# A change to a kernel

A Trainium2 kernel in raw Bass. Each change is traced through the code before it is run; then its result is given, and at the end why.

## The inputs

From the reference program:

~~~python
D_MODEL = 1024
BATCH = 1
SEQ = 512
DEPTH = 2
DEC_BATCH = 8
DEC_SEQ = 4
PAST_LEN = 4096
PAGE_SIZE = 128
MIX_WIDTH = D_MODEL
H_GLA = 4
DV_GLA = (MIX_WIDTH // 2) // H_GLA
DK_GLA = DV_GLA // 2
GATE_RANK = 16
GATE_TEMP = 16.0
H_RET = 4
DK_RET = (MIX_WIDTH // 2) // H_RET
DV_RET = DK_RET
D_FF = ((8 * D_MODEL // 3 + 127) // 128) * 128
CHUNK = 64
ROPE_BASE = 10000.0
EPS = 1e-6
PROJ_SIZES = (H_GLA * DK_GLA, H_GLA * DK_GLA, H_GLA * DV_GLA, H_GLA * DV_GLA, GATE_RANK,
              H_RET * DK_RET, H_RET * DK_RET, H_RET * DV_RET, H_RET * DV_RET)
PROJ_COLS = sum(PROJ_SIZES)
kernel_name = "hymba_gla_retnet_macaron_step"
_drawn_inputs = setup_inputs
def setup_inputs(seed: int = 0) -> dict:
    key = jax.random.key(seed)
    ks = jax.random.split(key, 16)
    f = jnp.float32
    nrm = lambda k, shape, s: jax.random.normal(k, shape, f) * s
    return {
        "x_prompt": nrm(ks[0], (BATCH, SEQ, D_MODEL), 1.0),
        "x_sample": nrm(ks[1], (DEC_BATCH, DEC_SEQ, D_MODEL), 1.0),
        "state_gla": nrm(ks[2], (DEPTH, DEC_BATCH, H_GLA, DK_GLA, DV_GLA), 2.0),
        "state_ret": nrm(ks[3], (DEPTH, DEC_BATCH, H_RET, DK_RET, DV_RET), 2.0),
        "norm_g": 1.0 + nrm(ks[4], (DEPTH, 6, D_MODEL), 0.05),
        "w1_gu": nrm(ks[5], (DEPTH, D_MODEL, 2 * D_FF), D_MODEL ** -0.5),
        "w1_down": nrm(ks[6], (DEPTH, D_FF, D_MODEL), D_FF ** -0.5),
        "w2_gu": nrm(ks[7], (DEPTH, D_MODEL, 2 * D_FF), D_MODEL ** -0.5),
        "w2_down": nrm(ks[8], (DEPTH, D_FF, D_MODEL), D_FF ** -0.5),
        "w_in": nrm(ks[9], (DEPTH, D_MODEL, PROJ_COLS), D_MODEL ** -0.5),
        "w_a2": nrm(ks[10], (DEPTH, GATE_RANK, H_GLA * DK_GLA), GATE_RANK ** -0.5),
        "b_a": nrm(ks[11], (DEPTH, H_GLA * DK_GLA), 0.1),
        "gn_gla": 1.0 + nrm(ks[12], (DEPTH, H_GLA * DV_GLA), 0.05),
        "gn_ret": 1.0 + nrm(ks[13], (DEPTH, H_RET * DV_RET), 0.05),
        "w_out": nrm(ks[14], (DEPTH, MIX_WIDTH, D_MODEL), MIX_WIDTH ** -0.5),
    }
def setup_inputs(seed=0):
    import zlib
    import numpy as np
    out = dict(_drawn_inputs(seed))
    spreads = {}
    factors = {}
    for name, (base, spread) in spreads.items():
        noise = np.random.default_rng([zlib.crc32(name.encode()), seed]).standard_normal(out[name].shape)
        drawn = base * np.exp(spread * noise) if base else spread * noise
        out[name] = __import__('jax').numpy.asarray(drawn.astype(out[name].dtype))
    for name, factor in factors.items():
        out[name] = (out[name] * factor).astype(out[name].dtype)
    return out
~~~

## The kernel

This version passes the check below. Parts that the changes do not touch are left out, as marked.

~~~python
from contextlib import ExitStack
import concourse.bass as bass
from concourse import mybir
F32 = mybir.dt.float32
F32R = mybir.dt.float32r
U8 = mybir.dt.uint8
ALU = mybir.AluOpType
ACT = mybir.ActivationFunctionType
# ... lines 9 to 14 stand in the diff
UNIT_KT = 8
CH = 128
LEVELS = (64, 32, 16, 8, 4, 2, 1)
X_PARTS = 4
class Signal:
    def __init__(self, sem, per_layer):
        self.sem, self.per = sem, per_layer
# ... lines 22 to 31 left out
def trunk_kernel(nc, x_prompt, x_sample, state_gla, state_ret, norm_g, w1_gu, w1_down, w2_gu, w2_down,
                 w_in, w_a2, b_a, gn_gla, gn_ret, w_out, consts, masks,
                 y_prompt, y_sample, gla_p, ret_p, gla_s, ret_s, gammas):
    DEPTH, NS, HG, DKG, DV = state_gla.shape
    HR, DKR = state_ret.shape[2:4]
    TP, D = x_prompt.shape[1:]
    DS = x_sample.shape[1]
    TS = NS * DS
    T = TP + TS
    HALF = T // 2
    KD = D // P
    FF = w1_down.shape[1]
    KF = FF // P
    GR = w_a2.shape[1]
    NCH = TP // CH
    HA = HG + HR
# ... lines 48 to 54 stand in the diff
    V_RET = V_GLA + DEPTH * HG
    V_BA = V_RET + DEPTH * HR
    NV = V_BA + DEPTH * QT
    GLA_V = 2 * HG * DKG
    GLA_G = GLA_V + HG * DV
    A_LO = GLA_G + HG * DV
    RET_Q = A_LO + GR
    RET_K = RET_Q + HR * DKR
    RET_V = RET_K + HR * DKR
    RET_G = RET_V + HR * DV
    IN_GROUPS = (("qk_a", 0), ("q_r", RET_Q), ("k_r", RET_K), ("v_a", GLA_V), ("v_r", RET_V),
# ... lines 66 to 75 stand in the diff
    STEPS = ["q", "k"] + list(range(NL))
    STEP_SLOTS = [6, 8, 10, 12, 14, 15, 16, 17, 18, 19]
# ... lines 78 to 82 left out
    DIAG_SLOT = STEP_SLOTS[-1] + 1
    ROT0 = 1 + UNITS
# ... lines 85 to 91 stand in the diff
                  ("rest of out", S), ("back", S))
    HALF_STEPS = {"out": ("squares", "root"), "scores": ("scores", "state")}
    TAIL_HALF_STEPS = (("back", 0), ("squares", 1), ("turn", 2), ("root", 1), ("scores", 2), ("back", 1), ("state", 2),
                       ("turn", 3), ("squares", 2), ("root", 2), ("scores", 3), ("back", 2), ("state", 3), ("turn", S),
                       ("scores", S), ("squares", 3), ("root", 3), ("back", 3), ("squares", S), ("root", S),
                       ("back", S))
    WARM_UP, WARM_POST, WARM_NORM, WARM_STEP = 7, (7, 0, 6), 2, 1
    assert NCH == 4
    BANK0 = (4, 4, 0, 4, 0)
    BACK_BANKS = ((2, 3), (5, 7), (1, 3), (5, 7), (1, 3))
    UPDATE_ORDER = tuple(range(HG, HA)) + tuple(range(HG))
    with ExitStack() as ctx:
        def sb(name, shape, dt=F32):
            return ctx.enter_context(nc.sbuf_tensor(name, shape, dt))
        def sem(name):
            return ctx.enter_context(nc.semaphore(name))
        def sig(name, per_layer):
            return Signal(sem(name), per_layer)
# ... lines 110 to 119 left out
        cst = sb("cst", [P, consts.shape[1]])
# ... lines 121 to 123 left out
        sq = sb("sq", [P, 2, T])
        tmp = sb("tmp", [P, 2, T])
        vecs = sb("vecs", [P, NV])
# ... lines 127 to 132 stand in the diff
            ("ret_state", [P, HR, NS, DV], F32), ("gla_state", [P, QT, NS, DV], F32),
            ("v_tok_s", [TS, HA, P], F32), ("k_tok_s", [TS, HR * P + QT * P], F32))
        sb("xs_place", [P, 2 * KD * T])
        h_hi, h_lo = overlay(("h_hi", [P, KF, T], F32R), ("h_lo", [P, KF, T], F32R))
        x_tok, vec_rows, mask_rows = overlay(("x_tok", [P, NCH + 1, D], F32), ("vec_rows", [P, P], F32),
                                             ("mask_rows", [P, masks.shape[1]], F32))
        y_tok, = overlay(("y_tok", [P, NCH + 1, D], F32))
        (qk_a, b_cum, e_buf, k_lvl, _, q_dec, k_dec, v_t, g_t, q_r, k_r, a_gla, a_gla_s, a_ret_s,
         w_a2_sb) = overlay(
# ... lines 142 to 146 left out
            ("g_t", [P, HA, T], F32),
# ... lines 148 to 154 stand in the diff
            ("a_ret", [P, HR, CH], F32),
            ("s_gla", [P, 2, QT, DV], F32), ("s_ret", [P, 2, HR, DV], F32),
# ... lines 157 to 168 left out
        ps = ctx.enter_context(nc.psum_tensor("ps", [P, 8, 512], F32))
        def pair(i):
            return ps[:, 2 * i:2 * i + 2, 0:HALF]
        def halves(ap):
            return ap.rearrange("p (a t) -> p a t", a=2)
# ... lines 174 to 176 left out
        ident, ones, eps = c("ident"), c("ones"), c("eps")
        cos, sin = c("cos"), c("sin")
        def gain(l, n, k):
            return vecs[:, bass.ds(l * (NN * KD) + (n * KD + k), 1)]
# ... lines 181 to 187 stand in the diff
        hi_split = sem("hi_split")
# ... lines 189 to 195 stand in the diff
        y_sq, y_read = sig("y_sq", 3 * KD), sig("y_read", 3 * KD)
        acc_step = sig("acc_step", 3 * (KD - 2))
        post_sum, post_log, post_ready = sig("post_sum", 3), sig("post_log", 3), sig("post_ready", 3)
        x_ready = sig("x_ready", 3 * KD)
# ... lines 200 to 203 left out
        in_read = sig("in_read", NIN)
# ... lines 205 to 211 left out
        NSTEP = NCH + 1
        turned, v_tok_ready, k_tok_ready = sig("turned", NSTEP), sig("v_tok_ready", NSTEP), sig("k_tok_ready", NSTEP)
        qd_ready, q_zeroed, q_masked = sig("qd_ready", NCH - 1), sig("q_zeroed", 1), sig("q_masked", 1)
# ... lines 215 to 221 stand in the diff
        oh_ready, ol_ready = sig("oh_ready", HA), sig("ol_ready", HA)
# ... lines 223 to 227 left out
        def wait(eng, signal, l, i):
            eng.wait_ge(signal.sem, signal.at(l, i))
# ... lines 230 to 233 left out
        UNIT_ORDER = tuple((u, half) for u in range(UNITS) for half in range(2))
        PAIR_ORDER = ((0, 0), (1, 0), (0, 1), (1, 1)) + UNIT_ORDER[4:]
# ... lines 236 to 243 stand in the diff
            eng.wait_ge(loaded, LOADS)
        YD = KD // 2
        W = YD * P
# ... lines 247 to 263 stand in the diff
                    .then_inc(x_loaded[i], 16)
            def unit(g, u, rows, kt):
                sp.wait_ge(split_ready[split_slot(u, 1)], 2 * g + (u // 2 + 1))
                sp.sem_inc(units_issued, 1)
                sp.dma_start(raw[:, u, 0:kt, :], rows.rearrange("(k p) m -> p k m", p=P)).then_inc(raw_ready[u], 16)
            def k_parts(g, w, l, cols, kts):
                k0 = 0
                for u in range(UNITS):
                    unit(g, u, w[l, k0 * P:(k0 + kts[u]) * P, cols], kts[u])
                    k0 += kts[u]
            def ffn(l, f, w_gu, w_down):
                with sp.Fori(0, UP_GROUPS) as i:
                    for u in range(UNITS):
                        unit(l * GROUPS + UP[f] + i, u, w_gu[l, :, bass.ds(i * (2 * P) + (u // 2 * P + u % 2 * FF), P)], KD)
                with sp.Fori(0, DOWN_GROUPS) as m:
# ... lines 279 to 288 stand in the diff
                ffn(l, 1, w2_gu, w2_down)
            y_rows, y_parts = y_prompt[0].rearrange("(c p) d -> p c d", p=P), NCH // 2
            for sem_, n, dst, src in ((y_copied, NCH, y_rows[:, :, 0:W], y_tok[:, 0:NCH, 0:W]),
# ... lines 292 to 294 left out
                sp.wait_ge(sem_, n)
                sp.dma_start(dst, src).then_inc(stored, 16)
            sp.wait_ge(y_copied, NCH + y_parts + 1)
# ... lines 298 to 301 left out
        def _(pool):
# ... lines 303 to 305 left out
            def group(g, kts, order=UNIT_ORDER):
                for i, (u, half) in enumerate(order):
                    _, k0, n = half_units(kts[u])[half]
                    s = split_slot(u, half)
                    pool.wait_ge(hi_split, g * (2 * UNITS) + (i + 1))
                    pool.tensor_tensor(w_lo[:, s, 0:n, :], raw[:, u, k0:k0 + n, :], w_hi[:, s, 0:n, :].bitcast(F32),
                                       ALU.subtract).then_inc(split_ready[s], 1)
# ... lines 313 to 329 left out
            with pool.Fori(0, DEPTH) as l:
                for f in range(2):
                    group(l * GROUPS + UP[f], FULL_KT, PAIR_ORDER)
                    with pool.Fori(1, UP_GROUPS) as i:
                        group(l * GROUPS + UP[f] + i, FULL_KT)
# ... lines 335 to 343 stand in the diff
        @block.tensor
        def _(pe):
            for s in range(SPLIT_SLOTS):
                pe.sem_inc(split_used[s], 1)
            def wait_split(g, u, half):
                pe.wait_ge(split_ready[split_slot(u, half)], 2 * g + (u // 2 + 3))
            def products(s, k, hi, lo, kx, bank, start, stop):
                for n, (w, v) in enumerate(((w_hi, hi), (w_hi, lo), (w_lo, hi))):
                    for a in range(2):
                        mm = pe.matmul(ps[:, bank + a, 0:HALF], w[:, s, k, :], v[:, kx, a * HALF:(a + 1) * HALF],
                                       start=(start and n == 0), stop=(stop and n == 2))
                return mm
            def unit(g, u, kt, hi, lo, k0, bank, first, last, before_k=None):
                for half, h0, n in half_units(kt):
                    s = split_slot(u, half)
                    wait_split(g, u, half)
                    for k in range(n):
                        if before_k:
                            before_k(k0 + h0 + k)
                        mm = products(s, k, hi, lo, k0 + h0 + k, bank, first and h0 + k == 0, last and h0 + k == kt - 1)
                    mm.then_inc(split_used[s], 1)
            def keep_clock_up(n):
                for _ in range(n):
                    pe.matmul(ps[:, 6, 0:2 * P], ones, cst[:, 0:2 * P], start=True, stop=True)
            def pre_stats(l, q):
                wait(pe, xsq_step, l, q * (KD - 1) + KD - 2)
# ... lines 370 to 393 stand in the diff
                unit(g0, 3, KD, xs_hi, xs_lo, 0, 6, True, True)
                with pe.Fori(1, UP_GROUPS) as i:
                    for par in range(2):
                        pe.wait_ge(up_scaled.sem, l * up_scaled.per + i * 2 + (f * KF + par - 1))
                        up_chunk(g0 + i, par)
                wait(pe, up_scaled, l, f * KF + KF - 2)
                def down_tile(m, par, before_k=None):
                    k0 = 0
                    for u in range(UNITS):
                        unit(l * GROUPS + DOWN[f] + m, u, DOWN_KT[u], h_hi, h_lo, k0, 2 * par, u == 0, u == UNITS - 1,
                             before_k=before_k)
                        k0 += DOWN_KT[u]
                down_tile(0, 0, before_k=lambda k: wait(pe, h_ready, l, f * KF + k))
                down_tile(1, 1)
                with pe.Fori(1, DOWN_GROUPS // 2) as i:
                    for par in range(2):
                        pe.wait_ge(y_read.sem, l * y_read.per + i * 2 + (2 * f * KD + par - 1))
                        down_tile(i * 2 + par, par)
                post_stats(l, 2 * f)
            def post_stats(l, q):
# ... lines 414 to 417 left out
                for a in range(2):
                    mm = pe.matmul(ps[:, 4 + a, 0:HALF], ones, sq[:, (KD - 1) % 2, a * HALF:(a + 1) * HALF], start=False,
                                   stop=True)
                mm.then_inc(post_sum.sem, 1)
# ... lines 422 to 438 stand in the diff
                wait(pe, prod_ready, l, 2 + n)
# ... lines 440 to 443 left out
                for c_ in range(NCH):
                    for hh in range(QT):
                        at = (c_ % 2 * QT + hh) * CH
                        mm = pe.matmul(ps[:, 4 + 2 * (n % 2) + c_ // 2, at:at + CH].rearrange("p (a t) -> p a t", a=2),
# ... lines 448 to 595 left out
            def out_projection(l):
                for m in range(KD):
                    if m >= 2:
                        wait(pe, y_read, l, KD + m - 2)
                    unit(l * GROUPS + (WOUT + m // UNITS), m % UNITS, KD, o_hi, o_lo, 0, 2 * (m % 2), True, True,
                         before_k=(lambda k: wait(pe, ol_ready, l, k)) if m == 0 else None)
# ... lines 602 to 605 left out
            pe.wait_ge(loaded, LOADS)
            pe.transpose(ps[:, 5, 0:NV], vec_rows[0:NV, :], ident[0:NV, 0:NV]).then_inc(vec_turned, 1)
            for d in range(KD):
                mm = pe.transpose(ps[:, 4, d * TS:(d + 1) * TS], x_tok[0:TS, NCH, d * P:(d + 1) * P], ident[0:TS, 0:TS])
            mm.then_inc(x_turned, 1)
            for d in range(KD):
                if d % (KD // X_PARTS) == 0:
                    pe.wait_ge(x_loaded[d // (KD // X_PARTS)], 16)
                if d >= 4:
                    pe.wait_ge(x_ready.sem, d - 2)
                for c_ in range(NCH):
                    mm = pe.transpose(ps[:, d % 4, c_ * P:(c_ + 1) * P], x_tok[:, c_, d * P:(d + 1) * P], ident)
# ... lines 618 to 632 stand in the diff
                        n = SCORE_SLOT[t]
# ... lines 634 to 645 left out
            for d in range(KD):
                pe.wait_ge(x_ready.sem, DEPTH * x_ready.per + (X0 - KD + d + 1))
                for c_ in range(NCH):
                    mm = pe.transpose(ps[:, 2 * c_ + d // YD, d % YD * P:(d % YD + 1) * P],
                                      x[:, d, c_ * P:(c_ + 1) * P], ident)
                if d % YD == YD - 1:
                    mm.then_inc(y_turned, 1)
            pe.wait_ge(y_copied, 2)
            for d in range(KD):
                mm = pe.transpose(ps[0:TS, 2 * (d // YD), d % YD * P:(d % YD + 1) * P], x[:, d, TP:T], ident)
# ... lines 656 to 664 stand in the diff
                wait(act, log_sig, l, q)
                act.activation(dst, dst, ACT.Exp, scale=-0.5).then_inc(ready_sig.sem, 1)
            def split_high(g, u, kts, halves_of=(0, 1)):
                for half in halves_of:
                    if half == 0:
                        act.wait_ge(raw_ready[u], g * 16 + 16)
                    _, k0, n = half_units(kts[u])[half]
                    s = split_slot(u, half)
                    act.wait_ge(split_used[s], 2 * g + (u // 2 + 1))
# ... lines 674 to 699 stand in the diff
                for par in range(2):
                    at = l * gate_scaled.per + i * 2 + (f * KF + par + 1)
                    act.wait_ge(gate_scaled.sem, at)
                    act.activation(tmp[:, 0, :], tmp[:, 0, :], ACT.Silu).then_inc(gate_silu.sem, 1)
                    act.wait_ge(h_prod.sem, at)
                    act.activation(h_hi[:, bass.ds(i * 2 + par, 1), :], tmp[:, 0:1, :], ACT.Copy).then_inc(hh_ready.sem, 1)
# ... lines 706 to 737 stand in the diff
                    if m >= 2:
                        wait(act, acc_step, l, q * (KD - 2) + max(m - 2, 1) - 1)
                    act.activation(halves(sq[:, m % 2, :]), pair(m % 2), ACT.Square).then_inc(y_sq.sem, 1)
                    act.activation(halves(y_tile(q, m)), pair(m % 2), ACT.Copy).then_inc(y_read.sem, 1)
# ... lines 742 to 758 left out
            def act_step(l, kind, c_):
# ... lines 760 to 772 left out
                elif kind == "squares":
                    wait(act, o_ready, l, c_)
                    for a in range(2):
# ... lines 776 to 784 stand in the diff
                        .then_inc(states_stored, 16)
                    act.dma_start(ret_p[l, 0].rearrange("h k v -> k h v"), s_ret[:, c_ % 2, :, :])\
                        .then_inc(states_stored, 16)
            def store_sample_state(l, i):
# ... lines 789 to 793 left out
                elif h % 2:
# ... lines 795 to 813 stand in the diff
                    o = act.activation(halves(e_buf[:, q, :]), pair(2 + q), ACT.Abs,
                                       bias=vecs[:, bass.ds(l * QT + (V_BA + q), 1)])
                o.then_inc(z_abs.sem, 1)
                wait(act, z_abs, l, 0)
                act.activation(e_buf[:, :, :], e_buf[:, :, :], ACT.Exp, scale=-1.0).then_inc(z_exp.sem, 1)
                wait(act, z_exp, l, 0)
                act.activation(e_buf[:, :, :], e_buf[:, :, :], ACT.Ln, bias=ones[:, 0:1]).then_inc(z_ln.sem, 1)
                for t in range(SCAN_SLOT, NIN):
# ... lines 822 to 824 left out
                    if t in DIFF_SLOT:
# ... lines 826 to 830 left out
                        else:
                            n = 0 if s == "k" else 1 + s
# ... lines 833 to 838 stand in the diff
                    if t in IN_SLOT_STEPS:
# ... lines 840 to 845 stand in the diff
                        .then_inc(states_loaded, 16)
# ... lines 847 to 852 left out
                for h in range(HA):
                    act.activation(o_hi[:, h, :], v_t[:, h, :], ACT.Copy).then_inc(oh_ready.sem, 1)
# ... lines 855 to 869 left out
        def _(dve):
            def pre_low(l, q, k):
                wait(dve, xh_ready, l, q * KD + k)
                dve.scalar_tensor_tensor(out=xs_lo[:, k, :], in0=x[:, k, :], scalar=gain(l, 2 * q, k),
                                         in1=xs_hi[:, k, :].bitcast(F32), op0=ALU.mult, op1=ALU.subtract)\
                   .then_inc(xs_ready.sem, 1)
            def add_x_squares(l, q):
                for k in range(1, KD):
                    wait(dve, xsq_ready, l, q * KD + k)
                    if k > 1:
                        wait(dve, xsq_step, l, q * (KD - 1) + k - 2)
                    dve.tensor_tensor(x_sq[:, 0, :], x_sq[:, 0, :], x_sq[:, k, :], ALU.add).then_inc(xsq_step.sem, 1)
# ... lines 882 to 907 left out
            def residual(l, q, pre=None):
                wait(dve, post_ready, l, q)
                def scale_y(k):
                    dve.tensor_tensor(y_tile(q, k), y_tile(q, k), acc[:, :], ALU.mult).then_inc(y_scaled.sem, 1)
                scale_y(0)
                for k in range(KD):
# ... lines 914 to 932 stand in the diff
                i += {"v_r": HG, "g_r": HG}.get(kind, 0)
                scale = DKG ** -0.5 if kind == "qk_a" and i < QT else 1.0
                dve.scalar_tensor_tensor(out=halves(out[:, i, :]), in0=src, scalar=scale, in1=r, op0=ALU.mult,
                                         op1=ALU.mult).then_inc(in_read.sem, 1)
            def rotate(l, n):
                buf, scale = (q_r, 1.0) if n < HR else (k_r, DKR ** -0.5)
# ... lines 939 to 1072 left out
            def sum_squares(l, c_):
                n = TS if c_ == S else CH
                wait(dve, o_sq, l, c_)
                if c_:
                    wait(dve, o_normed, l, c_ - 1)
                dve.tensor_reduce(rms[0:n, 0, :], sq[0:n, :, 0:4 * DV].rearrange("p a (h v) -> p a h v", v=DV), AX.X,
                                  ALU.add).then_inc(o_ms.sem, 1)
# ... lines 1080 to 1087 stand in the diff
                    o = dve.tensor_tensor(o_tok[0:n, 4 * a:4 * a + 4, :],
                                          ps[0:n, BANK0[c_] + 2 * a, :].rearrange("p (h v) -> p h v", v=DV),
                                          rms[0:n, 0, 4 * a:4 * a + 4].rearrange("p (h v) -> p h v", v=1)
                                          .broadcast_to([n, 4, DV]), ALU.mult)
                o.then_inc(o_normed.sem, 1)
# ... lines 1093 to 1141 left out
            dve.wait_ge(loaded, LOADS)
            dve.wait_ge(x_turned, 1)
            dve.tensor_copy(x[:, :, TP:T], ps[:, 4, 0:KD * TS].rearrange("p (d t) -> p d t", t=TS)).then_inc(x_ready.sem, 1)
# ... lines 1145 to 1161 stand in the diff
                        take_scores(l, TAKE_SLOT[t])
# ... lines 1163 to 1207 left out
                for m in range(KD):
                    add_squares(l, 1, m)
# ... lines 1210 to 1220 stand in the diff
            dve.wait_ge(y_turned, 3)
            dve.tensor_copy(y_tok[0:TS, NCH, W:2 * W], ps[0:TS, 2, :]).then_inc(y_copied_dve, 1)
# ... lines 1223 to 1226 left out
def _tables(np, HR, DKR, TP, NS, DS):
    TS = NS * DS
    T = TP + TS
# ... lines 1230 to 1236 left out
    half = DKR // 2
# ... lines 1238 to 1264 left out
    return tab, np.concatenate(parts, 1).astype(np.float32), [float(g) for g in gam]
def kernel(**inputs):
# ... lines 1267 to 1273 left out
    DEPTH, NS, HG, DKG, DV = given["state_gla"].shape
    HR, DKR = given["state_ret"].shape[2:4]
    B, TP, D = given["x_prompt"].shape
    DS = given["x_sample"].shape[1]
# ... lines 1278 to 1283 left out
    for i, shape in enumerate(outs):
# ... lines 1285 to 1288 left out
~~~

## The check

Each version is built for the chip and then run in the instruction-level simulator with its race detector on. The run must end, and the outputs must be finite and agree with the reference within bounds. A version can fail by a data race, a semaphore race, a deadlock, NaN or inf, wrong values, a read of memory that it has not written, or a refusal by the build. The simulator fills memory that was never written with NaN and refuses most reads of bytes that still belong to an earlier tile. The race detector takes semaphore waits and drains, with what follows from them, as order. Queue order serves between TensorE's matmuls and transposes, except in the row-tile case below; on another engine it does not order a compute instruction's write after an earlier compute instruction's read, whatever the distance. It also counts as data races, when nothing orders them, two engines on one PSUM bank and 32-partition quadrant, reads included; two matmuls from different row tiles of one tiling mode into one bank and quadrant; and two Pool instructions in which different Q7 cores both read or both write the same 16 partitions, the cores being counted from each operand's start partition. A wait on an engine's compute instruction covers its earlier compute instructions. Most reads of SBUF or PSUM bytes last written under another tensor's name are refused, padding included.

## Change 1, to the kernel above

~~~diff
--- before.py
+++ after.py
@@ -9,6 +9,7 @@
 AX = mybir.AxisListType
 P = 128
 EPS = 1e-6
+LN_EXP = "natural_log_exp_and_others"
 GATE_TEMP = 16.0
 SPLIT_SLOTS = 4
 UNITS = 4
@@ -48,7 +49,6 @@
     QT = HG * DKG // P
     NN = norm_g.shape[1]
     DOWN_KT = [(KF + UNITS - 1 - u) // UNITS for u in range(UNITS)]
-    ALO_KT = [KD // UNITS] * UNITS
     FULL_KT = [KD] * UNITS
     cc, _ = const_layout(HR, T, TS, NS)
     V_GLA = DEPTH * NN * KD
@@ -66,10 +66,10 @@
                  ("g_a", GLA_G), ("g_r", RET_G))
     NIN = 1 + UNITS * len(IN_GROUPS)
     UP_GROUPS, DOWN_GROUPS, OUT_GROUPS = KF // 2, KD, KD // UNITS
-    UP = (0, UP_GROUPS + DOWN_GROUPS + 1 + len(IN_GROUPS) + OUT_GROUPS)
+    UP = (0, UP_GROUPS + DOWN_GROUPS + len(IN_GROUPS) + OUT_GROUPS)
     DOWN = (UP[0] + UP_GROUPS, UP[1] + UP_GROUPS)
     WIN = DOWN[0] + DOWN_GROUPS
-    WOUT = WIN + 1 + len(IN_GROUPS)
+    WOUT = WIN + len(IN_GROUPS)
     GROUPS = DOWN[1] + DOWN_GROUPS
     NL = len(LEVELS)
     SCAN_SLOT = 5
@@ -85,7 +85,8 @@
     V_LAST = 5 * UNITS
     G0 = V_LAST + 1
     S = NCH
-    IN_BANK = [0, 2, 4] + [2 * ((t + 1) % 2) for t in range(3, NIN)]
+    IN_ORDER = (1, 2, 3, 0) + tuple(range(4, NIN))
+    IN_BANK = [6, 0, 2, 4] + [2 * (t % 2) for t in range(4, NIN)]
     IN_SLOT_STEPS = {23: ("turn", 0), 24: ("scores", 0), 25: ("out", 0), 27: ("turn", 1), 28: ("scores", 1)}
     TAIL_STEPS = (("back", 0), ("out", 1), ("turn", 2), ("scores", 2), ("back", 1), ("turn", 3), ("out", 2),
                   ("scores", 3), ("back", 2), ("turn", S), ("out", 3), ("scores", S), ("out", S), ("back", 3),
@@ -127,6 +128,8 @@
         half_gain = sb("half_gain", [P, DEPTH * NN * KD])
         chunk_decay = sb("chunk_decay", [P, QT, NCH + NS])
         rms = sb("rms", [P, 2, HA])
+        a_raw = sb("a_raw", [P, KD, GR])
+        a_w = sb("a_w", [P, KD, 2 * GR], F32R)
         xs_hi, xs_lo = overlay(("xs_hi", [P, KD, T], F32R), ("xs_lo", [P, KD, T], F32R))
         y, = overlay(("y", [P, KD, T], F32))
         ret_state, gla_state, v_tok_s, k_tok_s = overlay(
@@ -148,7 +151,7 @@
             ("q_r", [P, HR, T], F32), ("k_r", [P, HR, T], F32),
             ("a_gla", [P, 2, NCH, 2, CH], F32),
             ("a_gla_s", [TS, 2, 2, TS], F32), ("a_ret_s", [TS, HR, TS], F32),
-            ("w_a2_sb", [GR, QT * P], F32))
+            ("w_a2_sb", [2 * GR, QT * P], F32))
         v_tok, k_tok, a_ret, s_gla, s_ret, o_tok = overlay(
             ("v_tok", [P, 2, HA, P], F32),
             ("k_tok", [P, HR * P + QT * P], F32),
@@ -181,7 +184,7 @@
         def post_gain(l, q, k):
             table = vecs if q == 1 else half_gain
             return table[:, bass.ds(l * (NN * KD) + ((2 * q + 1) * KD + k), 1)]
-        tables_loaded, x_loaded = sem("tables_loaded"), [sem(f"x_loaded{i}") for i in range(X_PARTS)]
+        tables_loaded, masks_loaded, x_loaded = sem("tables_loaded"), sem("masks_loaded"), [sem(f"x_loaded{i}") for i in range(X_PARTS)]
         loaded, vec_turned, vec_ready = sem("loaded"), sem("vec_turned"), sem("vec_ready")
         raw_ready = [sem(f"raw_ready{i}") for i in range(UNITS)]
         units_issued, mask_begun, sample_begun = sem("units_issued"), sem("mask_begun"), sem("sample_begun")
@@ -189,7 +192,8 @@
         split_ready = [sem(f"split_ready{i}") for i in range(SPLIT_SLOTS)]
         split_used = [sem(f"split_used{i}") for i in range(SPLIT_SLOTS)]
         x_turned = sem("x_turned")
-        w_a2_loaded = sem("w_a2_loaded")
+        w_a2_loaded, a_loaded = sem("w_a2_loaded"), sem("a_loaded")
+        a_high, a_split, a_done = sig("a_high", 1), sig("a_split", 1), sig("a_done", 1)
         xh_ready, xs_ready = sig("xh_ready", 3 * KD), sig("xs_ready", 3 * KD)
         xsq_ready, xsq_step, pre_sum = sig("xsq_ready", 3 * KD), sig("xsq_step", 3 * (KD - 1)), sig("pre_sum", 3)
         pre_log, pre_ready = sig("pre_log", 3), sig("pre_ready", 3)
@@ -215,7 +219,7 @@
         ret_scores, a_ret_ready = sig("ret_scores", NSTEP), sig("a_ret_ready", NSTEP)
         state_delta, state_ready = sig("state_delta", NCH), sig("state_ready", NCH)
         o_ready, o_sq, o_ms = sig("o_ready", NSTEP), sig("o_sq", NSTEP), sig("o_ms", NSTEP)
-        o_root, o_rms, o_normed = sig("o_root", NSTEP), sig("o_rms", NSTEP), sig("o_normed", NSTEP)
+        o_log, o_root, o_normed = sig("o_log", NSTEP), sig("o_root", NSTEP), sig("o_normed", NSTEP)
         o_turned, o_gated = sig("o_turned", NSTEP), sig("o_gated", NSTEP)
         v_masked, s_delta, s_updated = sig("v_masked", HA), sig("s_delta", HA), sig("s_updated", HA)
         states_stored, states_loaded = sem("states_stored"), sem("states_loaded")
@@ -236,8 +240,7 @@
         def wait_unit(eng, g, u):
             eng.wait_ge(split_used[split_slot(u, 1)], 2 * g + (u // 2 + 2))
         def wait_in_tile(eng, l, t):
-            j, u = ((t - 1) // UNITS + 1, (t - 1) % UNITS) if t else (0, UNITS - 1)
-            wait_unit(eng, l * GROUPS + (WIN + j), u)
+            wait_unit(eng, l * GROUPS + (WIN + (t - 1) // UNITS), (t - 1) % UNITS)
         def y_tile(q, k):
             return (y_out if q == 1 else y)[:, k, :]
         def ahead_of_wait(eng):
@@ -247,17 +250,10 @@
         X0 = KD + 1
         STATE_DMAS = (2 + QT + HR) * 16
         STATE_LOADS = (QT + HR) * 16
-        LOADS = 7 * 16
+        LOADS = 6 * 16
         @block.sync
         def _(sp):
             sp.dma_start(cst[:, 0:cc["cos"][0]], consts[:, 0:cc["cos"][0]]).then_inc(loaded, 16)
-            sp.dma_start(mask_rows[:, :], masks).then_inc(loaded, 16)
-            sp.dma_start(x_tok[0:TS, NCH, :], x_sample.rearrange("b t d -> (b t) d")).then_inc(loaded, 16)
-            for row, v in ((0, norm_g.rearrange("l n (k p) -> (l n k) p", p=P)),
-                           (V_GLA, gn_gla.rearrange("l (k p) -> (l k) p", p=P)),
-                           (V_RET, gn_ret.rearrange("l (k p) -> (l k) p", p=P)),
-                           (V_BA, b_a.rearrange("l (k p) -> (l k) p", p=P))):
-                sp.dma_start(vec_rows[row:row + v.shape[0], :], v).then_inc(loaded, 16)
             for i in range(X_PARTS):
                 cols = slice(i * D // X_PARTS, (i + 1) * D // X_PARTS)
                 sp.dma_start(x_tok[:, 0:NCH, cols], x_prompt[0, :, cols].rearrange("(c p) d -> p c d", p=P))\
@@ -279,10 +275,9 @@
                     k_parts(l * GROUPS + DOWN[f] + m, w_down, l, bass.ds(m * P, P), DOWN_KT)
             with sp.Fori(0, DEPTH) as l:
                 ffn(l, 0, w1_gu, w1_down)
-                k_parts(l * GROUPS + WIN, w_in, l, slice(A_LO, A_LO + P), ALO_KT)
                 for j, (_, col) in enumerate(IN_GROUPS):
                     for u in range(UNITS):
-                        unit(l * GROUPS + (WIN + 1 + j), u, w_in[l, :, col + u * P:col + (u + 1) * P], KD)
+                        unit(l * GROUPS + (WIN + j), u, w_in[l, :, col + u * P:col + (u + 1) * P], KD)
                 with sp.Fori(0, OUT_GROUPS) as j:
                     for u in range(UNITS):
                         unit(l * GROUPS + WOUT + j, u, w_out[l, :, bass.ds(j * (UNITS * P) + u * P, P)], KD)
@@ -335,9 +330,12 @@
                     with pool.Fori(0, DOWN_GROUPS) as i:
                         group(l * GROUPS + DOWN[f] + i, DOWN_KT)
                     if f == 0:
-                        group(l * GROUPS + WIN, ALO_KT)
-                        with pool.Fori(0, len(IN_GROUPS)) as i:
-                            group(l * GROUPS + (WIN + 1) + i, FULL_KT)
+                        wait(pool, a_high, l, 0)
+                        pool.tensor_tensor(a_w[:, :, GR:2 * GR], a_raw[:, :, :], a_w[:, :, 0:GR].bitcast(F32),
+                                           ALU.subtract).then_inc(a_split.sem, 1)
+                        group(l * GROUPS + WIN, FULL_KT, PAIR_ORDER)
+                        with pool.Fori(1, len(IN_GROUPS)) as i:
+                            group(l * GROUPS + WIN + i, FULL_KT)
                         mask_queries(l)
                         with pool.Fori(0, OUT_GROUPS) as i:
                             group(l * GROUPS + WOUT + i, FULL_KT)
@@ -370,24 +368,24 @@
                 for a in range(2):
                     mm = pe.matmul(ps[:, 6 + a, 0:HALF], ones, x_sq[:, 0, a * HALF:(a + 1) * HALF], start=True, stop=True)
                 mm.then_inc(pre_sum.sem, 1)
-            def x_split(l, q):
-                return lambda k: wait(pe, xs_ready, l, q * KD + k)
             def up_chunk(g, par):
                 for j in range(2):
                     unit(g, 2 * par + j, KD, xs_hi, xs_lo, 0, 4 * par + 2 * j, True, True)
-            def ffn(l, f):
-                g0 = l * GROUPS + UP[f]
-                keep_clock_up(WARM_UP)
+            def first_pair(l, q, g0):
                 for half, k0, n in half_units(KD):
                     for j in range(2):
                         wait_split(g0, j, half)
                     for k in range(n):
-                        wait(pe, xs_ready, l, 2 * f * KD + k0 + k)
+                        wait(pe, xs_ready, l, q * KD + k0 + k)
                         for j in range(2):
                             mm = products(split_slot(j, half), k, xs_hi, xs_lo, k0 + k, 2 * j, k0 + k == 0,
                                           k0 + k == KD - 1)
                             if k == n - 1:
                                 mm.then_inc(split_used[split_slot(j, half)], 1)
+            def ffn(l, f):
+                g0 = l * GROUPS + UP[f]
+                keep_clock_up(WARM_UP)
+                first_pair(l, 2 * f, g0)
                 unit(g0, 2, KD, xs_hi, xs_lo, 0, 4, True, True)
                 pre_stats(l, 2 * f)
                 wait(pe, pre_log, l, 2 * f)
@@ -422,17 +420,26 @@
                 keep_clock_up(WARM_POST[q])
             def in_tile(l, t):
                 j, u = (t - 1) // UNITS, (t - 1) % UNITS
-                if t >= 3:
-                    wait(pe, in_read, l, t - 2 if t >= 5 else t - 3)
-                unit(l * GROUPS + (WIN + 1 + j), u, KD, xs_hi, xs_lo, 0, IN_BANK[t], True, True)
+                if t >= 4:
+                    wait(pe, in_read, l, t - 2 if t >= 6 else t - 4)
+                unit(l * GROUPS + (WIN + j), u, KD, xs_hi, xs_lo, 0, IN_BANK[t], True, True)
+            def gate_tile(l):
+                wait(pe, a_split, l, 0)
+                wait(pe, pre_log, l, 1)
+                for k in range(KD):
+                    for n, v in enumerate((xs_hi, xs_lo)):
+                        for a in range(2):
+                            mm = pe.matmul(ps[0:2 * GR, IN_BANK[0] + a, 0:HALF], a_w[:, k, :],
+                                           v[:, k, a * HALF:(a + 1) * HALF], start=(k == 0 and n == 0),
+                                           stop=(k == KD - 1 and n == 1))
+                mm.then_inc(a_done.sem, 1)
             def gate_logits(l):
-                wait(pe, in_read, l, 2)
-                pe.wait_ge(w_a2_loaded, l * 16 + 16)
-                wait(pe, pre_log, l, 1)
+                wait(pe, in_read, l, 3)
+                pe.wait_ge(w_a2_loaded, l * 32 + 32)
                 for q in range(QT):
                     for a in range(2):
                         mm = pe.matmul(ps[:, 4 + 2 * q + a, 0:HALF], w_a2_sb[:, q * P:(q + 1) * P],
-                                       tmp[0:GR, 0, a * HALF:(a + 1) * HALF], start=True, stop=True)
+                                       tmp[0:2 * GR, 0, a * HALF:(a + 1) * HALF], start=True, stop=True)
                 mm.then_inc(z_ready.sem, 1)
             def level_scores(l, n):
                 m = LEVELS[n]
@@ -618,15 +625,12 @@
                 mm.then_inc(x_turned, 1)
             with pe.Fori(0, DEPTH) as l:
                 ffn(l, 0)
-                k0 = 0
-                for u in range(UNITS):
-                    unit(l * GROUPS + WIN, u, ALO_KT[u], xs_hi, xs_lo, k0, 0, u == 0, u == UNITS - 1,
-                         before_k=x_split(l, 1))
-                    k0 += ALO_KT[u]
-                for t in range(1, NIN):
+                first_pair(l, 1, l * GROUPS + WIN)
+                in_tile(l, 3)
+                pre_stats(l, 1)
+                gate_tile(l)
+                for t in range(UNITS, NIN):
                     in_tile(l, t)
-                    if t == 1:
-                        pre_stats(l, 1)
                     if t == UNITS:
                         gate_logits(l)
                     if t in SCORE_SLOT:
@@ -656,9 +660,10 @@
             mm.then_inc(y_turned, 1)
         @block.scalar
         def _(act):
-            def pre_tile(l, q, k, done):
-                act.wait_ge(x_ready.sem, done)
+            def pre_high(l, q, k):
+                act.wait_ge(x_ready.sem, l * x_ready.per + (X0 + (q - 1) * KD + k + 1))
                 act.activation(xs_hi[:, k, :], x[:, k, :], ACT.Copy, scale=gain(l, 2 * q, k)).then_inc(xh_ready.sem, 1)
+            def pre_square(l, q, k):
                 act.activation(x_sq[:, k, :], x[:, k, :], ACT.Square).then_inc(xsq_ready.sem, 1)
             def inverse_root(l, q, dst, bank_pair, log_sig, ready_sig):
                 act.activation(halves(dst), pair(bank_pair), ACT.Ln, bias=eps, scale=1.0 / D).then_inc(log_sig.sem, 1)
@@ -674,26 +679,31 @@
                     act.activation(w_hi[:, s, 0:n, :], raw[:, u, k0:k0 + n, :], ACT.Copy).then_inc(hi_split, 1)
             def split_in(l, t):
                 if t < NIN:
-                    split_high(l * GROUPS + (WIN + 1 + (t - 1) // UNITS), (t - 1) % UNITS, FULL_KT)
+                    split_high(l * GROUPS + (WIN + (t - 1) // UNITS), (t - 1) % UNITS, FULL_KT)
                 else:
                     split_high(l * GROUPS + WOUT, t - NIN, FULL_KT)
+            def first_group(l, q):
+                return l * GROUPS + (UP[0], WIN, UP[1])[q]
             def pre_norm(l, q):
-                first_up = l * GROUPS + UP[q // 2]
+                g = first_group(l, q)
+                if l == 0 and q == 0:
+                    for k in range(KD):
+                        pre_high(l, q, k)
+                        if 1 <= k <= 4:
+                            split_high(g, (k - 1) % 2, FULL_KT, ((k - 1) // 2,))
+                    act.dma_start(cst[:, cc["cos"][0]:], consts[:, cc["cos"][0]:]).then_inc(tables_loaded, 16)
+                    act.dma_start(mask_rows[:, :], masks).then_inc(masks_loaded, 16)
+                    for k in range(KD):
+                        pre_square(l, q, k)
+                else:
+                    for k in range(KD):
+                        pre_high(l, q, k)
+                        pre_square(l, q, k)
+                for u in (2, 3):
+                    split_high(g, u, FULL_KT)
                 if q == 0:
-                    split_high(first_up, 0, FULL_KT, (0,))
-                    split_high(first_up, 1, FULL_KT, (0,))
-                for k in range(KD):
-                    pre_tile(l, q, k, l * x_ready.per + (X0 + (q - 1) * KD + k + 1))
-                    if q == 0 and k == 1:
-                        split_high(first_up, 0, FULL_KT, (1,))
-                        split_high(first_up, 1, FULL_KT, (1,))
-                    if q == 1 and k in (3, 5):
-                        split_high(l * GROUPS + WIN, (k + 1) // 2, ALO_KT)
-                for n in range(2):
-                    if q == 1:
-                        split_in(l, 1 + n)
-                    else:
-                        split_high(first_up, 2 + n, FULL_KT)
+                    act.dma_start(a_raw[:, :, :], w_in[l, :, A_LO:A_LO + GR].rearrange("(k p) m -> p k m", p=P))\
+                        .then_inc(a_loaded, 16)
                 wait(act, pre_sum, l, q)
                 inverse_root(l, q, rstd_pre[:, :], 3, pre_log, pre_ready)
             def up_pair(l, f, i, next_kts):
@@ -706,32 +716,37 @@
                     for u in (2 * par, 2 * par + 1):
                         split_high(l * GROUPS + UP[f] + i + 1, u, next_kts)
             def up(l, f):
+                act.preload_act_table(ACT.Silu)
                 with act.Fori(0, UP_GROUPS - 1) as i:
                     up_pair(l, f, i, FULL_KT)
                 up_pair(l, f, UP_GROUPS - 1, DOWN_KT)
+            def first_units(l, q, units):
+                if q == 2 and l == DEPTH - 1:
+                    return
+                g = first_group(l + q // 2, (q + 1) % 3)
+                for u, half in units:
+                    split_high(g, u, FULL_KT, (half,))
             def split_before(l, q, g0, m):
-                if q != 1 and m + 1 < KD:
+                if m + 1 == KD:
+                    first_units(l, q, PAIR_ORDER[0:3])
+                elif q != 1:
                     split_high(g0 + m + 1, 0, DOWN_KT)
                     split_high(g0 + m + 1, 1, DOWN_KT, (0,))
-                elif q == 0:
-                    split_high(l * GROUPS + WIN, 0, ALO_KT)
-                    split_high(l * GROUPS + WIN, 1, ALO_KT, (0,))
-                elif q == 1 and m + 1 == KD:
-                    split_high(l * GROUPS + UP[1], 0, FULL_KT, (0,))
-                    split_high(l * GROUPS + UP[1], 1, FULL_KT, (0,))
-                    split_high(l * GROUPS + UP[1], 0, FULL_KT, (1,))
             def split_behind(l, q, g0, m):
-                if q != 1 and m + 1 < KD:
+                if m + 1 == KD:
+                    first_units(l, q, PAIR_ORDER[3:4])
+                elif q != 1:
                     split_high(g0 + m + 1, 1, DOWN_KT, (1,))
                     split_high(g0 + m + 1, 2, DOWN_KT)
                     split_high(g0 + m + 1, 3, DOWN_KT)
-                elif q == 0:
-                    split_high(l * GROUPS + WIN, 1, ALO_KT, (1,))
-                elif q == 1 and m + 2 < KD:
+                elif m + 2 < KD:
                     split_high(g0 + (m + 2) // UNITS, (m + 2) % UNITS, FULL_KT)
-                elif q == 1 and m + 1 == KD:
-                    split_high(l * GROUPS + UP[1], 1, FULL_KT, (1,))
             def post_norm(l, q, g0, last_unit, after_tile=None):
+                if q != 1:
+                    act.preload_act_table_set(LN_EXP)
+                if q == 0:
+                    act.wait_ge(a_loaded, l * 16 + 16)
+                    act.activation(a_w[:, :, 0:GR], a_raw[:, :, :], ACT.Copy).then_inc(a_high.sem, 1)
                 for m in range(KD):
                     split_before(l, q, g0, m)
                     wait_unit(act, *last_unit(g0, m))
@@ -776,9 +791,15 @@
                         o = act.activation(sq[0:n, a, 0:4 * DV], ps[0:n, b0 + 2 * a, :], ACT.Square)
                     o.then_inc(o_sq.sem, 1)
                 elif kind == "root":
+                    if c_ == 0:
+                        act.preload_act_table_set(LN_EXP)
                     wait(act, o_ms, l, c_)
-                    act.activation(rms[0:n, 1, :], rms[0:n, 0, :], ACT.Sqrt, bias=eps[0:n], scale=1.0 / DV)\
-                        .then_inc(o_root.sem, 1)
+                    act.activation(rms[0:n, 1, :], rms[0:n, 0, :], ACT.Ln, bias=eps[0:n], scale=1.0 / DV)\
+                        .then_inc(o_log.sem, 1)
+                    wait(act, o_log, l, c_)
+                    act.activation(rms[0:n, 0, :], rms[0:n, 1, :], ACT.Exp, scale=-0.5).then_inc(o_root.sem, 1)
+                    if c_ == 0:
+                        act.preload_act_table(ACT.Silu)
                 if kind == "root" and c_ == NCH - 1:
                     wait(act, state_ready, l, c_)
                     act.dma_start(gla_p[l, 0].rearrange("(q p) k v -> (p k) q v", p=2), s_gla[:, c_ % 2, :, :])\
@@ -795,19 +816,25 @@
                     wait(act, s_updated, l, i)
                     act.dma_start(gla_s[l, :, h - 1:h + 1].rearrange("b p k v -> (p k) b v"),
                                   gla_state[:, h // 2, :, :]).then_inc(states_stored, 16)
+            act.preload_act_table_set(LN_EXP)
+            act.dma_start(x_tok[0:TS, NCH, :], x_sample.rearrange("b t d -> (b t) d")).then_inc(loaded, 16)
+            for row, v in ((0, norm_g.rearrange("l n (k p) -> (l n k) p", p=P)),
+                           (V_GLA, gn_gla.rearrange("l (k p) -> (l k) p", p=P)),
+                           (V_RET, gn_ret.rearrange("l (k p) -> (l k) p", p=P)),
+                           (V_BA, b_a.rearrange("l (k p) -> (l k) p", p=P))):
+                act.dma_start(vec_rows[row:row + v.shape[0], :], v).then_inc(loaded, 16)
             act.wait_ge(vec_turned, 1)
             act.activation(vecs[:, :], ps[:, 5, 0:NV], ACT.Copy).then_inc(vec_ready, 1)
             act.wait_ge(vec_ready, 1)
             act.activation(half_gain[:, :], vecs[:, 0:DEPTH * NN * KD], ACT.Copy, scale=0.5).then_inc(vec_ready, 1)
-            act.wait_ge(raw_ready[1], 16)
-            act.dma_start(cst[:, cc["cos"][0]:], consts[:, cc["cos"][0]:]).then_inc(tables_loaded, 16)
-            with act.Fori(0, DEPTH) as l:
+            for l in range(DEPTH):
                 pre_norm(l, 0)
                 up(l, 0)
                 post_norm(l, 0, l * GROUPS + DOWN[0], down_unit)
-                act.dma_start(w_a2_sb[:, :], w_a2[l]).then_inc(w_a2_loaded, 16)
+                for i in range(2):
+                    act.dma_start(w_a2_sb[i * GR:(i + 1) * GR, :], w_a2[l]).then_inc(w_a2_loaded, 16)
                 pre_norm(l, 1)
-                for t in range(3, SCAN_SLOT + 2):
+                for t in range(UNITS + 1, SCAN_SLOT + 2):
                     split_in(l, t)
                 wait(act, z_ready, l, 0)
                 for q in range(QT):
@@ -833,6 +860,8 @@
                             wait(act, diff_ready, l, n)
                             act.activation(e_buf[:, :, :], e_buf[:, :, :], ACT.Exp, scale=1.0 / GATE_TEMP)\
                                 .then_inc(exp_ready.sem, 1)
+                    if t == G0 - 1:
+                        act.preload_act_table(ACT.Silu)
                     if t >= G0:
                         wait(act, in_read, l, t)
                         act.activation(g_t[:, t - G0, :], g_t[:, t - G0, :], ACT.Silu).then_inc(silu_done.sem, 1)
@@ -840,6 +869,7 @@
                         kind, c_ = IN_SLOT_STEPS[t]
                         for part in HALF_STEPS.get(kind, (kind,)):
                             act_step(l, part, c_)
+                act.preload_act_table_set(LN_EXP)
                 wait(act, in_read, l, NIN - 1)
                 for h in range(HR):
                     act.dma_start(ret_state[:, h, :, :], state_ret[l, :, h].rearrange("b k v -> k b v"))\
@@ -914,19 +944,22 @@
                     if k + 1 < KD:
                         scale_y(k + 1)
                     if pre is not None and k >= 2:
-                        pre_low(l, pre, k - 2)
+                        pre_low(*pre, k - 2)
                     wait(dve, y_scaled, l, q * KD + k)
                     dve.scalar_tensor_tensor(out=x[:, k, :], in0=y_tile(q, k), scalar=post_gain(l, q, k), in1=x[:, k, :],
                                              op0=ALU.mult, op1=ALU.add).then_inc(x_ready.sem, 1)
                 if pre is not None:
-                    pre_low(l, pre, KD - 2)
-                    pre_low(l, pre, KD - 1)
-                    add_x_squares(l, pre)
+                    pre_low(*pre, KD - 2)
+                    pre_low(*pre, KD - 1)
+                    add_x_squares(*pre)
             def take_tile(l, t):
-                wait_in_tile(dve, l, t)
+                if t:
+                    wait_in_tile(dve, l, t)
+                else:
+                    wait(dve, a_done, l, 0)
                 src, r = pair(IN_BANK[t] // 2), halves(rstd_pre[:, :])
                 if t == 0:
-                    dve.tensor_tensor(halves(tmp[0:GR, 0, :]), src[0:GR], r[0:GR], ALU.mult).then_inc(in_read.sem, 1)
+                    dve.tensor_tensor(halves(tmp[0:2 * GR, 0, :]), src[0:2 * GR], r[0:2 * GR], ALU.mult).then_inc(in_read.sem, 1)
                     return
                 kind, i = IN_GROUPS[(t - 1) // UNITS][0], (t - 1) % UNITS
                 out = {"qk_a": qk_a, "v_a": v_t, "q_r": q_r, "k_r": k_r, "v_r": v_t, "g_a": g_t, "g_r": g_t}[kind]
@@ -1080,8 +1113,6 @@
             def norm_outputs(l, c_):
                 n = TS if c_ == S else CH
                 wait(dve, o_root, l, c_)
-                dve.reciprocal(rms[0:n, 0, :], rms[0:n, 1, :]).then_inc(o_rms.sem, 1)
-                wait(dve, o_rms, l, c_)
                 if c_:
                     wait(dve, o_turned, l, c_ - 1)
                 for a in range(2):
@@ -1145,17 +1176,20 @@
             for d in range(KD):
                 dve.wait_ge(x_turned, d + 2)
                 dve.tensor_copy(x[:, d, 0:TP], ps[:, d % 4, :]).then_inc(x_ready.sem, 1)
+                if d >= 2:
+                    pre_low(0, 0, d - 2)
+            pre_low(0, 0, KD - 2)
+            pre_low(0, 0, KD - 1)
+            add_x_squares(0, 0)
+            dve.wait_ge(masks_loaded, 16)
             dve.tensor_copy(msk[:, :], mask_rows[:, :])
-            with dve.Fori(0, DEPTH) as l:
-                for k in range(KD):
-                    pre_low(l, 0, k)
-                add_x_squares(l, 0)
+            for l in range(DEPTH):
                 up(l, 0)
                 for m in range(KD):
                     add_squares(l, 0, m)
-                residual(l, 0, pre=1)
-                for t in range(NIN):
-                    if t == 0:
+                residual(l, 0, pre=(l, 1))
+                for t in IN_ORDER:
+                    if t == IN_ORDER[0]:
                         wait(dve, pre_ready, l, 1)
                         dve.wait_ge(tables_loaded, 16)
                     if t in TAKE_SLOT:
@@ -1210,11 +1244,11 @@
                     update_sample_state(l, m)
                     if m + 2 < HA:
                         mask_values(l, m + 2)
-                residual(l, 1, pre=2)
+                residual(l, 1, pre=(l, 2))
                 up(l, 1)
                 for m in range(KD):
                     add_squares(l, 2, m)
-                residual(l, 2)
+                residual(l, 2, pre=(l + 1, 0) if l + 1 < DEPTH else None)
             dve.wait_ge(y_turned, 2)
             for c_ in range(NCH // 2, NCH):
                 dve.tensor_copy(y_tok[:, c_, W:2 * W], ps[:, 2 * c_ + 1, :]).then_inc(y_copied_dve, 1)
~~~

### Trace

1. Hunks in order.
- Constants: `LN_EXP` is added and `ALO_KT` removed. `UP`, `WOUT` and `GROUPS` shrink by one group.
- `IN_ORDER` is new and `IN_BANK` changes: tile 0 goes to bank 6, tiles 1, 2, 3 to banks 0, 2, 4.
- Buffers: `a_raw`, `a_w`, and `w_a2_sb` with 32 rows.
- Semaphores: `masks_loaded`, `a_loaded`, `a_high`, `a_split`, `a_done`, `o_log`. `o_rms` is gone and `LOADS` is 6*16.
- SP: small loads move to ACT and the ALO units go.
- Pool: it computes the low half of `a_w` and splits WIN in `PAIR_ORDER`.
- PE: `first_pair` serves ffn and WIN; `gate_tile` is new; `in_tile` and `gate_logits` waits change.
- ACT: `pre_high`/`pre_square`, `first_units`, table preloads, Ln/Exp root, two `w_a2` DMAs, static layer loop.
- DVE: `take_tile` 0 covers 32 rows, the reciprocal goes, `pre_low(0, 0, ...)` moves into the x copy loop, and `residual` takes a pair.

2. Loads. On `loaded`: cst 1, x_sample 1, vec rows 4, so 6*16 = 96 = `LOADS`, and every waiter needs the full count. `mask_rows` arrives under `masks_loaded`, which DVE awaits before the `msk` copy. ACT issues that DMA after `pre_high(7)`, which needs `x_ready` >= 9; DVE reaches 9 without masks. No cycle there.

3. Who writes `a_w`? The DMA fills all of `a_raw`; ACT waits `a_loaded` l*16+16 and writes columns 0:16; Pool waits `a_high` and writes 16:32; PE waits `a_split`. In layer 1 the rewrite follows ACT's `z_ready` wait of layer 0, which follows `in_read`, `a_done` and `a_split`. Closed. The operands are SBUF for Pool and F32R pairs for PE. Rows 0:16 give high-weight products and 16:32 low-weight ones; `w_a2` stacked twice sums them. `w_a2_loaded` reaches 32 then 64, matching l*32+32.

4. Banks in the input projection. `gate_tile` writes banks 6 and 7 after `pre_log(l, 1)`, ACT's read of pair 3. Take order is 1, 2, 3, 0, so `in_read` indices 0 to 3. In_tile 4 (bank 0) waits index 0, tile 1. In_tile 5 (bank 2) waits index 1, tile 2. In_tile 6 (bank 0) waits index 4, tile 4. In_tile 28 (bank 0) waits index 26, tile 26. `gate_logits` writes 4 to 7 and waits index 3, covering tiles 3 and 0. The parity flip for the tail steps meets left-out lines, so it stays undecided.

5. Split order. At m = 7, `first_units` gives (0,0), (1,0), (0,1), then (1,1), matching Pool's `PAIR_ORDER` for WIN, UP[1] and the next UP[0]. Last layer with q = 2 returns. In the first `pre_norm`, k = 1 to 4 gives the same order. The slots awaited belong to units 2 and 3 of the preceding tile, and PE's tile 7 needs `y_read` of tile 5, already issued. Closed.

6. Root. Ln writes `rms[.,1]`, ACT waits `o_log`, Exp with -0.5 writes `rms[.,0]`, DVE waits `o_root`. DVE's reduction read of row 1 does not exist and its write of row 0 is awaited by `o_ms`. Values match 1/sqrt.

7. The DVE start loop: copy d from `ps[:, d % 4, :]`, then `if d >= 2: pre_low(0, 0, d - 2)`. Copies increment `x_ready` to d + 2. `pre_low(0,0,0)` follows copy 2 and needs `xh_ready` 1, which ACT gives at `x_ready` >= 2. There is no deadlock. `gain` reads vecs behind ACT's `vec_ready` wait. Question: what did `xs_ready` also protect before? Formerly every `pre_low` of layer 0 stood behind all eight copies, so PE's wait for `xs_ready` 1 also covered the reads of banks 0 to 3.

8. PE in that stretch. Transposes d = 4 to 7 refill banks 0 to 3 and wait `x_ready` >= d - 2; d = 7 waits 5, meaning copies 0 to 3. Then comes `ffn(0, 0)`: `keep_clock_up` writes bank 6 with no wait. `first_pair` awaits half 0 of units 0 and 1, then `xs_ready` >= 1, then issues `products` with start for k = 0 into banks 0 and 1 (j = 0) and 2 and 3 (j = 1).

9. Do the split waits supply the missing order? ACT splits (0,0) after `pre_high(1)`, `x_ready` >= 3, and (1,0) after `pre_high(2)`, `x_ready` >= 4. Pool waits only `hi_split` in `group`. Value 4 means copies 0 to 2. `xs_ready` 1 also means copies 0 to 2. The transpose wait adds copy 3. Copy 4 reads bank 0, copy 5 bank 1, copy 6 bank 2, copy 7 bank 3; none is before PE's k = 0 products in any printed wait. The wait for `xs_ready` 7, after copy 8 - 1 = 7 completes the loop, comes only at k = 6; value 3 at k = 2 follows copy 4, too late for k = 0. PE overwrites transposed data that DVE has yet to read, on all quadrants. The Trainium skill's PSUM page says a TensorE write beside a VectorE read of one bank and quadrant raises a collision error, and nothing in the chip arbitrates.

10. Correction to step 9: `xs_ready` value n follows copy n + 1, so value 6 (k = 5) is the first to follow copy 7. The finding stands.

11. Ranking: the unordered pair is bank 0, DVE copy 4 against PE's first up product in layer 0. The detector goes by waits, so timing luck from weight loads does not hide it. If the overwrite did happen, values would also be wrong, but the race is met first. Forecast: a data race on PSUM at the start of the first layer.

Verdict before the run: it fails with a data race (chance of passing: 5 in 100).

### Result

The version failed with a data race.

~~~text
PsumBankConflict: PSUM bank conflict (core 0): PE WRITE(ps) and the earlier DVE READ(ps) both use PSUM bank 0, partitions 0-31, and nothing orders them: the earlier instruction is DVE instruction #8 and engine PE is only synchronized with DVE instructions through #6.
Prior Instruction I-8175 : DVE TensorCopy wait:S[x_turned]>=6 out=[dt.float32@x_set+2176:[[4352, 128], [1, 512]]] in=[dt.float32@ps_set:[[4096, 128], [1, 512]]]  update:S[x_ready]++1
Current Instruction I-1078 :  PE Matmult wait:S[xs_ready]>=R[PE_tmp_1075] out=[dt.float32@ps_set:[[4096, 128], [1, 272]]] in=[dt.float32r@xs_hi_set:[[4352, 128], [1, 272]], dt.float32r@w_hi_set:[[2048, 128], [1, 128]]] start_tensor_calc=True stop_tensor_calc=False tile_size=(128, 128) tile_position=(0, 0) 
~~~

## Trying a fix

Step 9 found it. DVE #8, waiting `x_turned` >= 6, is copy d = 4; the PE Matmult is the first product in bank 0; synchronization through #6 reaches copy 3. PE needs copy 7's count, `X0` = 9, before `ffn(0, 0)`, which orders all four banks.

~~~diff
--- before.py
+++ after.py
@@ -624,4 +624,5 @@
                     mm = pe.transpose(ps[:, d % 4, c_ * P:(c_ + 1) * P], x_tok[:, c_, d * P:(d + 1) * P], ident)
                 mm.then_inc(x_turned, 1)
+            pe.wait_ge(x_ready.sem, X0)
             with pe.Fori(0, DEPTH) as l:
                 ffn(l, 0)
~~~

The sample copy and eight prompt copies make `x_ready` 9, so every read of banks 0 to 3 precedes the first product. No cycle appears: the copies need the transposes, already issued, and `xh_ready`, for which ACT needs only earlier copies, loaded units and initial slot counts. Later layers pass through `post_ready`. The main risk is a second fault hidden behind this one, likeliest where the flipped tile banks meet left-out tail waits. Chance of passing: 77 in 100.

The patched version passed the check.

The pass confirms the cure, in the simulator only; the patched version was not run on a chip. The wait also holds back `keep_clock_up`, which writes bank 6. So "before `ffn(0, 0)`" asks too much: the wait could stand between `keep_clock_up(WARM_UP)` and `first_pair` with that layer's count. The try's "only" omits `act.wait_ge(vec_turned, 1)`, which PE satisfies before the prompt transposes. Its "initial slot counts" hold for any slot that `split_slot`, which is left out, returns.

## Why change 1 failed

The rule is the checker's: two engines on one PSUM bank and 32-partition quadrant need an order made by waits or drains. The Trainium skill's PSUM page agrees: an overlap raises `PSUM_COLLISION` without arbitration, and colliding reads mostly get wrong data. Before the change, layer 0's `pre_low` calls stood behind every copy and the `msk` copy, so PE's first `xs_ready` wait covered all the reads. A chip would be harmed when the accesses overlap, and also when a product lands before the copy that still has to read its bank.

The trace in hindsight. The forecast was right, by the real cause. Steps 8 and 9 decided it: the last transpose's wait and the first `xs_ready` wait leave the later copies open.

Step 9 is false in taking `xs_ready` 7, waited for at k = 6, as the first value that follows copy 7: `xs_ready` 6, waited for at k = 5, already follows copy 7. Step 10 gives the right value.

Step 5 rested on `split_slot` and step 4 left the tail's bank parity open, both in left-out lines. The failing run stopped at the start of layer 0 and settles neither. The patched version keeps those parts, so its pass closes them for the simulator only. The forecast of the try feared a second fault there; none showed. Step 5's "units 2 and 3 of the preceding tile" can fit only the down projections: in `out_projection` each unit is a tile of its own.

To carry over. When a producer's signal is moved earlier in its queue, list every instruction that used to precede it and that its waiters relied on it to cover, here the PSUM reads still ahead in the copy loop, and look for another order that puts each of them before the waiter's first conflicting access, judged in PSUM by bank and quadrant.
